# A change to a kernel

A Trainium2 kernel in raw Bass. Each change is traced through the code before it is run; then its result is given, and at the end why.

## The inputs

From the reference program:

~~~python
D_MODEL = 1024
BATCH = 1
SEQ = 256
DEPTH = 2
CHUNK = 64
EPS = 1e-6
HEAD_DIM = 64
ATTN_WIDTH = D_MODEL // 2
ATTN_HEADS = ATTN_WIDTH // HEAD_DIM
ROPE_DIM = HEAD_DIM // 4
ROPE_THETA = 500000.0
IDX_HEADS = 4
IDX_DIM = 64
IDX_SCALE = (IDX_DIM ** -0.5) * (IDX_HEADS ** -0.5)
TOPK_MAX = 256
QBLOCK = 64
CONV_WIDTH = D_MODEL // 2
CONV_GROUPS = 8
CONV_K = 3
N_BRANCH = 2
MLP_HIDDEN = 4 * D_MODEL
PROJ_SIZES = (ATTN_WIDTH, ATTN_WIDTH, ATTN_WIDTH, IDX_HEADS * IDX_DIM, IDX_DIM, IDX_HEADS,
              CONV_WIDTH, CONV_WIDTH, CONV_WIDTH, N_BRANCH * D_MODEL)
IN_COLS = sum(PROJ_SIZES)
DEPTH_2 = 1
N_HEADS_A = 8
N_KV_A = 2
GROUP_A = N_HEADS_A // N_KV_A
N_HEADS_B = 8
WINDOW = 128
WIN_BLOCK = 128
T5_BUCKETS = 32
T5_MAX_DIST = 128
GRID_W = 64
NA_ROWS = 8
NA_COLS = 16
PEER_HEADS = 8
PEER_KEYS = 128
N_EXPERTS = PEER_KEYS * PEER_KEYS
PEER_QDIM = 256
PEER_HALF = PEER_QDIM // 2
PEER_TOPK = 16
PEER_CHUNK = 128
NEG = -1e30
W_QA = N_HEADS_A * HEAD_DIM
def setup_inputs(seed=0):
    out = dict(first_inputs(seed))
    for name, value in second_inputs(seed + 1).items():
        if name != "x":
            out[name + "_2"] = value
    return out
def setup_inputs(seed=0):
    import zlib
    import numpy as np
    out = dict(_drawn_inputs(seed))
    spreads = {}
    factors = {'norm1_g_2': 4.387,
     'sink_a_2': 64.0,
     'out_norm_a_2': 58.667,
     'out_norm_b_2': 51.328,
     'final_g_2': 23.235,
     'norm2_g_2': 13.419}
    for name, (base, spread) in spreads.items():
        noise = np.random.default_rng([zlib.crc32(name.encode()), seed]).standard_normal(out[name].shape)
        drawn = base * np.exp(spread * noise) if base else spread * noise
        out[name] = __import__('jax').numpy.asarray(drawn.astype(out[name].dtype))
    for name, factor in factors.items():
        out[name] = (out[name] * factor).astype(out[name].dtype)
    return out
~~~

## The kernel

This version passes the check below. Parts that the changes do not touch are left out, as marked.

~~~python
import numpy as np
from contextlib import ExitStack
import concourse.bass as bass
from concourse import mybir
F32 = mybir.dt.float32
F32R = mybir.dt.float32r
U32 = mybir.dt.uint32
ALU = mybir.AluOpType
ACT = mybir.ActivationFunctionType
AX = mybir.AxisListType
ENG = mybir.EngineType
P = 128
T, D = 256, 1024
NT, KD = T // P, D // P
LAYERS = 2
H, DH = 8, 64
W = H * DH
KW = W // P
IH = 4
# ... lines 20 to 22 left out
HID = 4 * D
KH = HID // P
# ... lines 25 to 29 left out
PH, PK, PT = 8, 128, 16
BIAS_W = T + P
T5_W = BIAS_W + P
NA_DR = 2 * ROWS - 1
# ... lines 34 to 37 left out
PIECE = 1024
RING = 4
AHEAD = 3
N_LAYER = 60 + 2 * KH
ADA_GROUPS = 6
ADA_RING = 4
ADA_PER_LAYER = ADA_GROUPS // LAYERS
# ... lines 45 to 48 left out
FIRST = PH * SEL_PIECES + RING
# ... lines 50 to 53 left out
    def wait(self, *marks):
        for mark in marks:
            if mark is None:
                continue
            sem, value = mark
            if isinstance(value, int):
                if self.seen.get(sem.name, 0) >= value:
                    continue
                self.seen[sem.name] = value
            self.eng.wait_ge(sem, value)
    def done(self, instruction):
        instruction.then_inc(self.sem, 1)
        self.n += 1
        return self.sem, self.n
    def go(self, marks, method, *args, **kw):
        self.wait(*marks)
        return self.done(method(*args, **kw))
    def restart(self):
        self.n, self.seen = 0, {}
def build(nc, stream, x_in, gains1, gains2, gain_cols, conv_w, w_ada, b_ada, c_cols, kept_in, rope_in, na_mask_in,
          t5_in, t5_hot, rpb_pad, sinks, sub_keys, gain_out, out):
    ctx = ExitStack()
    with ctx:
        def sb(c, name, shape, dt=F32):
            return c.enter_context(nc.sbuf_tensor(name, shape, dt))
        def sem(name):
            return ctx.enter_context(nc.semaphore(name))
# ... lines 81 to 85 left out
        raw = sb(ctx, "raw", [P, RING, PIECE])
        w_hi = sb(ctx, "w_hi", [P, RING, PIECE], F32R)
        w_lo = sb(ctx, "w_lo", [P, RING, PIECE], F32R)
        u_hi = sb(ctx, "u_hi", [P, KD, T], F32R)
        u_lo = sb(ctx, "u_lo", [P, KD, T], F32R)
        a_hi = sb(ctx, "a_hi", [P, 2, T], F32R)
        a_lo = sb(ctx, "a_lo", [P, 2, T], F32R)
        kept = sb(ctx, "kept", [P, 2 * P + PT])
        ident, iota, iota16 = kept[:, 0:P], kept[:, P:2 * P], kept[:, 2 * P:2 * P + PT]
        st = sb(ctx, "st", [P, 10, NT])
        c_col, c_tmp = sb(ctx, "c_col", [P, KD]), sb(ctx, "c_tmp", [P, 2, KD])
        one, one_r = sb(ctx, "one", [P, 1]), sb(ctx, "one_r", [P, 1], F32R)
        c_col = c_col[:, :]
        bank = [ctx.enter_context(nc.psum_tensor(f"bank{i}", [P, 512], F32)) for i in range(8)]
        landed = [sem(f"landed{i}") for i in range(RING)]
        s_hi = sem("s_hi")
        s_split = sem("s_split")
        s_used = sem("s_used")
        s_relu = sem("s_relu")
        s_act = sem("s_act")
        s_kept, s_gain0, s_gain, s_cw, s_rope, s_c = (sem(n) for n in (
            "s_kept", "s_gain0", "s_gain", "s_cw", "s_rope", "s_c"))
        s_t5, s_t5w, s_t5b, s_na, s_gain2, s_sink, s_naw, s_sk = (sem(n) for n in (
# ... lines 109 to 116 left out
        s_free = sem("s_ada_row_free")
        s_ada1, s_ada2 = sem("s_ada_norm1"), sem("s_ada_rest")
        s_x = [sem(f"s_x{i}") for i in range(2 * NT)]
        s_t5r = sem("s_t5r")
        s_t5c = sem("s_t5c")
# ... lines 122 to 132 left out
        PE = Line(nc.tensor, sem("s_pe"))
        AC = Line(nc.scalar, sem("s_ac"))
        VE = Line(nc.vector, sem("s_ve"))
        lines = (PE, AC, VE)
        compute = bass.OrderedEngineSet([ENG.PE, ENG.Activation, ENG.DVE])
        V, S, M, G = nc.vector, nc.scalar, nc.tensor, nc.gpsimd
        at = {"piece": 0, "quads": 0}
        bank_marks = [[None, None], [None, None]]
        def dyn(k):
            return at["quads"] * k
        def split(c):
            s = c % RING
            nc.scalar.wait_ge(landed[s], dyn(16) + 16 * (c // RING + 1))
            if c >= RING:
                nc.scalar.wait_ge(s_used, dyn(RING) + (c - RING + 1))
            nc.scalar.activation(w_hi[:, s, :], raw[:, s, :], ACT.Copy).then_inc(s_hi, 1)
            nc.vector.wait_ge(s_hi, dyn(RING) + (c + 1))
            nc.vector.tensor_tensor(w_lo[:, s, :], raw[:, s, :], w_hi[:, s, :].bitcast(F32),
                                    ALU.subtract).then_inc(s_split, 1)
        def next_piece(last=False):
            c = at["piece"]
            at["piece"] = c + 1
            if not last:
                split(c + AHEAD)
            nc.tensor.wait_ge(s_split, dyn(RING) + (c + 1))
            return c % RING
        def used(instruction):
            instruction.then_inc(s_used, 1)
            return s_used, dyn(RING) + at["piece"]
        def mm3(o, lh, ll, rh, rl, start, stop):
            M.matmul(o, lh, rh, start=start, stop=False, skip_group_check=True)
            M.matmul(o, lh, rl, start=False, stop=False, skip_group_check=True)
            return M.matmul(o, ll, rh, start=False, stop=stop, skip_group_check=True)
        def piece_b(o, rhs_hi, rhs_lo, kt=KD, parts=1, last=False, ready=None):
            s = next_piece(last)
            for part in range(parts):
                for k in range(kt):
                    if ready is not None:
                        PE.wait(*ready[k])
                    col = (part * kt + k) * P
                    i = mm3(o[part], w_hi[:, s, col:col + P], w_lo[:, s, col:col + P],
                            rhs_hi[:, k, :], rhs_lo[:, k, :], k == 0, k == kt - 1)
            return used(i)
        def piece_a(o, lhs, ks, width, first, final):
            s = next_piece()
            for j, k in enumerate(ks):
                for tt in range(NT):
                    lh, ll = (u[:, k, tt * P:(tt + 1) * P] for u in lhs)
                    for n in range(width // 512):
                        col = j * width + n * 512
                        last = final and j == len(ks) - 1
                        i = mm3(o[tt][n], lh, ll, w_hi[:, s, col:col + 512],
                                w_lo[:, s, col:col + 512], first and j == 0, last)
                        if last and width == D:
                            bank_marks[tt][n] = PE.done(i) if tt + n < NT else None
            m = used(i)
            if final and width == D:
                bank_marks[NT - 1][1] = m
            return m
# ... lines 192 to 198 stand in the diff
        def transposes(b, sources, marks):
            take(b)
            PE.wait(*marks)
            for j, src in enumerate(sources):
                i = M.transpose(bank[b][:, j * P:(j + 1) * P], src, ident)
            return PE.done(i)
        def split_bank(src, hi, lo, mark, extra=()):
            m = AC.go((mark, *extra), S.activation, hi, src, ACT.Copy)
            return VE.go((m, mark), V.tensor_tensor, lo, src, hi.bitcast(F32), ALU.subtract), m
        def inverse_root(ss, width, n):
            v = ss[:, 1, 0:n]
            m = VE.go(ss_marks, V.tensor_scalar, v, ss[:, 0, 0:n], 1.0 / width, EPS, ALU.mult, ALU.add)
            return root(ss, n, m)
        def root(ss, n, m):
# ... lines 213 to 216 left out
            VE.wait(m1)
            for _ in range(3):
                m = VE.go((m,), V.tensor_tensor, t, y, y, ALU.mult)
# ... lines 220 to 279 stand in the diff
            return [[bank[0][:, :], bank[1][:, :]], [bank[2][:, :], bank[3][:, :]]]
        SAME_GROUP = [slice(h, h + 2) for h in range(0, H, 2)]
        SAME_PARITY = [slice(h, h + 3, 2) for h in (0, 1, 4, 5)]
        def attention(tt, nk, q, k, v, bias, bias_mark, buf, o, marks, pairs, sink=None):
            p, pt = buf["p"], buf["pt"]
            mx, nm, sm, ri, es = (buf["rows"][:, j, :] for j in range(5))
            for hp in range(H // 2):
                sbank = buf["score_banks"][hp]
                take(sbank)
                PE.wait(*marks)
                for e, h in enumerate(range(H)[pairs[hp]]):
                    i = M.matmul(bank[sbank][:, e * nk:(e + 1) * nk], q(h), k(h), start=True, stop=True,
                                 skip_group_check=True)
                m = PE.done(i)
# ... lines 294 to 300 stand in the diff
            if sink is None:
# ... lines 302 to 362 left out
        xn = sb(ph1, "xn", [P, NT, D])
        space = sb(ph1, "space", [P, 4, D])
        buf = {"p": space[:, 0:2, :].rearrange("p a (h n) -> p (a h) n", n=T),
               "pt": space[:, 2:4, :].rearrange("p a (h n) -> p a h n", n=P),
               "rows": sb(ph1, "rows", [P, 5, H]), "score_banks": (0, 1, 2, 3), "turn_banks": (6, 7)}
        o_sb = sb(ph1, "o_sb", [P, NT, W])
        qT, kT = sb(ph1, "qT", [P, KW, T]), sb(ph1, "kT", [P, KW, T])
        v_sb = sb(ph1, "v_sb", [P, NT, W])
        ph1a = ph1.enter_context(ExitStack())
        gains = sb(ph1a, "gains", [P, 2 * LAYERS, D])
# ... lines 373 to 376 left out
        gate = sb(ph1a, "gate", [P, 2 * KD, T])
        iqT, ikT = sb(ph1a, "iqT", [P, 2, T]), sb(ph1a, "ikT", [P, T])
        iwT, iw = sb(ph1a, "iwT", [P, T]), sb(ph1a, "iw", [P, NT, IH])
        work = sb(ph1a, "work", [P, 2, T])
# ... lines 381 to 386 stand in the diff
        o_hi, o_lo = sb(ph1a, "o_hi", [P, KW, T], F32R), sb(ph1a, "o_lo", [P, KW, T], F32R)
# ... lines 388 to 391 left out
        ada_hi = y_hi[:, :, :].rearrange("p a n -> p (a n)")
# ... lines 393 to 408 stand in the diff
                "a p n -> (a p) n")).then_inc(landed[s], 16)
# ... lines 410 to 414 left out
        hot = buf["p"][0:DH, 0:2, :].rearrange("p a n -> p (a n)")
        t5 = buf["p"][0:DH, 2, 0:H]
        t5_row = buf["p"][0:H, 3:5, :].rearrange("p a n -> p (a n)")
        G.dma_start(hot, t5_hot).then_inc(s_t5, 16)
        G.dma_start(t5, t5_in).then_inc(s_t5, 16)
        G.dma_start(c_col, c_cols).then_inc(s_c, 16)
        G.dma_start(rope[:, :, :].rearrange("p a n -> p (a n)"), rope_in[:, 0:4 * T]).then_inc(s_rope, 16)
# ... lines 422 to 433 stand in the diff
            G.wait_ge(s_used, n)
# ... lines 435 to 456 left out
        def start_ada(layer):
            after_tile(layer * KH + 1)
            for g in range(ADA_PER_LAYER):
                G.dma_start(ada_acc[:, g, :], b_ada[layer * ADA_PER_LAYER + g]).then_inc(s_bada, 16)
        def store_ada(g):
# ... lines 462 to 464 left out
            G.sem_inc(s_free, 1)
        G.sem_inc(s_free, 1)
        start_ada(0)
        for g in range(ADA_PER_LAYER):
            for k in range(KD):
                load_ada(0, g * KD + k)
# ... lines 471 to 491 stand in the diff
                plan = [("iq", iqT, 0, 2), ("ik", ikT, 0, 1), ("k", kT, 0, 2), ("k", kT, 2, 2),
                        ("q", qT, 0, 2), ("q", qT, 2, 2)]
                for n, (name, dst, f, parts) in enumerate(plan):
                    b = 5 - n % 2
                    take(b)
                    for e in range(parts):
                        m = piece_b([bank[b][:, e * T:(e + 1) * T]], *U)
# ... lines 499 to 505 stand in the diff
                take(0), take(1)
                for g in range(KD // 2):
                    m = piece_a([[bank[0][:, :]], [bank[1][:, :]]], U, (2 * g, 2 * g + 1), 512,
                                g == 0, g == KD // 2 - 1)
# ... lines 510 to 516 stand in the diff
                for f in (0, 2):
                    for name in ("cC", "ch"):
                        b = 4 if name == "cC" else 5
                        take(b)
                        piece_b([bank[b][:, 0:T]], *U)
# ... lines 522 to 529 stand in the diff
                                      bank[b][:, :].rearrange("p (a n) -> p a n", a=2),
# ... lines 531 to 535 left out
                for f in (0, 2):
# ... lines 537 to 539 left out
                    for ff in (f, f + 1):
                        m = VE.go((got["prod"], cw_m), V.tensor_scalar, yc[:, ff, :],
                                  prod[:, ff, 0:T], cw[:, ff, 0:1], None, ALU.mult)
# ... lines 543 to 548 stand in the diff
                    m = VE.go((m, m2), V.tensor_tensor, dst, dst, bank[b][:, :], ALU.mult)
# ... lines 550 to 552 left out
                for f in range(0, 2 * KD, 2):
                    b = 4 + (f // 2) % 2
                    take(b)
# ... lines 556 to 565 stand in the diff
                        got["y"] = split_bank(yc[:, cols, :], y_hi[:, cols, :], y_lo[:, cols, :],
                                              y_marks.pop(0))
            def rope_of(name, dst, f, parts, b):
                n = parts * T
                d = dst[:, :] if name == "ik" else dst[:, f:f + 2, :].rearrange("p a n -> p (a n)")
                PE.wait(got[name, f], (s_rope, 32))
                VE.wait((s_rope, 32))
# ... lines 573 to 579 left out
                m = VE.go((m, m1), V.tensor_tensor, d, d, r, ALU.add)
# ... lines 581 to 597 stand in the diff
                rope_of("ik", ikT, 0, 1, 6)
                yield
                for tt in range(NT):
                    nk = (tt + 1) * P
                    PE.wait(got["iq", 0, "r"], got["ik", 0, "r"])
# ... lines 603 to 679 left out
            for g in range(KD // 2):
# ... lines 681 to 689 left out
                m = VE.go((ma, got["gate"], got.get(("cc", e))), V.scalar_tensor_tensor, cc[:, e, :],
                          g0, 1.0, bank[pb][:, :], ALU.add, ALU.mult)
# ... lines 692 to 697 left out
                if g:
# ... lines 699 to 716 stand in the diff
                nc.scalar.activation(relu[:, q, :], bank[4 + q][:, 0:T], ACT.Relu).then_inc(s_relu, 1)
                nc.vector.wait_ge(s_relu, tile + 1)
                nc.vector.tensor_tensor(relu[:, q, :], relu[:, q, :], bank[4 + q][:, 0:T],
                                        ALU.mult).then_inc(s_act, 1)
                nc.vector.wait_ge(s_act, tile * 3 + 1)
                if not first:
                    nc.vector.wait_ge(s_used, m[1] + 1)
                nc.vector.tensor_copy(a_hi[:, q, :], relu[:, q, :]).then_inc(s_act, 1)
# ... lines 725 to 744 stand in the diff
                                  layer * (16 * ADA_PER_LAYER * KD // ADA_RING)
                                  + g * (16 * KD // ADA_RING) + 16 * (k // ADA_RING + 1))
                if k == 0:
                    nc.vector.wait_ge(s_bada, layer * (16 * ADA_PER_LAYER) + 16 * ADA_PER_LAYER)
                else:
                    nc.vector.wait_ge(s_ada, n)
                total = ada_acc[:, bass.ds(g, 1), :].rearrange("p a n -> p (a n)")
                nc.vector.scalar_tensor_tensor(total, ada_raw[:, k % ADA_RING, :], c_act[:, k:k + 1], total,
                                               ALU.mult, ALU.add).then_inc(s_ada, 1)
            def ada_split(g):
# ... lines 755 to 757 left out
                nc.scalar.activation(ada_hi, total, ACT.Copy).then_inc(s_ahi, 1)
                nc.vector.wait_ge(s_ahi, n + 1)
                nc.vector.tensor_tensor(ada_lo, total, ada_hi.bitcast(F32), ALU.subtract).then_inc(s_alo, 1)
            def ada_sum(g):
# ... lines 762 to 772 left out
                nc.scalar.wait_ge(s_free, n + 1)
# ... lines 774 to 776 left out
                i.then_inc(s_row, 1)
# ... lines 778 to 814 stand in the diff
        gate1 = sb(ph1b, "gate1", [P, D])
# ... lines 816 to 818 left out
        mx_hi, mx_lo = sb(ph1b, "mx_hi", [P, KD, T], F32R), sb(ph1b, "mx_lo", [P, KD, T], F32R)
# ... lines 820 to 829 left out
        og, junk = sb(ph1b, "og", [P, 2, W]), sb(ph1b, "junk", [P, 2, W])
# ... lines 831 to 835 left out
        row = H * NA_DR * P
# ... lines 837 to 861 left out
        for j, g in ((2, 3), (3, 4)):
# ... lines 863 to 870 stand in the diff
        def modulated_to_u(src, marks, scaled, j):
            ready, late = [], []
            VE.wait(scaled)
# ... lines 874 to 876 left out
            for g in range(KD // 2):
# ... lines 878 to 880 left out
                for e in range(2):
# ... lines 882 to 887 left out
                    if len(late) > 1:
                        lower_tile(*late.pop(0))
# ... lines 890 to 911 stand in the diff
        m = VE.go((m,), V.tensor_scalar, st[:, 4, :], st[:, 9, :], 1.0 / D, None, ALU.mult)
# ... lines 913 to 915 left out
        for tt in range(NT):
# ... lines 917 to 919 left out
        U = (u_hi, u_lo)
        r1_mark = root(st2, NT, m1)
        for tt in range(NT):
# ... lines 923 to 931 left out
        def unit(tt, kind, q, k, v, bias, bias_mark, o, ready, order, turn_banks, limit=None):
# ... lines 933 to 1041 left out
        def project():
# ... lines 1043 to 1075 left out
            for tt in range(NT):
                mv = AC.go((m,), S.activation, v_sb[:, tt, :], bank[4 + tt][:, :], ACT.Copy)
# ... lines 1078 to 1080 left out
        def branch_scales(kind):
            marks = [got["squares", kind, tt] for tt in range(NT)]
# ... lines 1083 to 1093 stand in the diff
            for n in range(2):
# ... lines 1095 to 1108 left out
        for n, _ in enumerate(main):
# ... lines 1110 to 1123 left out
        next(b0, None)
# ... lines 1125 to 1137 stand in the diff
        for tt in range(NT):
            m = VE.go((m,), V.tensor_scalar, xn[:, tt, :], x[:, tt, :], st[:, 3, tt:tt + 1], None, ALU.mult)
        h2_ready = modulated_to_u(xn, (m,), scaled, 1)
        AC.wait(x_marks[NT - 1][1])
        S.dma_start(x_dram.rearrange("t p d -> p t d"), x[:, :, :]).then_inc(s_park, 16)
        ph1.close()
        Z = sb(ctx, "Z", [P, PK * T])
# ... lines 1145 to 1192 left out
        CH = Line(nc.vector, s_chain)
# ... lines 1194 to 1395 left out
        def expert_down(q, tile, first=False, last=False, more=True):
            if more:
                weighted(1 - q, tile + 1, dyn(RING) + at["piece"])
# ... lines 1399 to 1406 left out
        acc = [[bank[0][:, :], bank[1][:, :]], [bank[2][:, :], bank[3][:, :]]]
# ... lines 1408 to 1410 left out
        quads, piece = at["quads"], at["piece"]
# ... lines 1412 to 1418 left out
        xr = Z[:, 0:NT * D].rearrange("p (t n) -> p t n", t=NT)
        g2, gf = Z[:, NT * D:(NT + 1) * D], Z[:, (NT + 1) * D:(NT + 2) * D]
        yo = Z[:, (NT + 2) * D:(2 * NT + 2) * D].rearrange("p (t n) -> p t n", t=NT)
# ... lines 1422 to 1428 left out
        VE.wait((s_back, 48))
        S.wait_ge(s_back, 48)
        marks = [[None, None], [None, None]]
        for tt in range(NT):
            for n in range(2):
                cols = slice(n * 512, (n + 1) * 512)
                m1 = VE.go((m,), V.tensor_tensor, yo[:, tt, cols], bank[2 * tt + n][:, :], g2[:, cols],
# ... lines 1436 to 1443 stand in the diff
                m1 = VE.go((m,), V.scalar_tensor_tensor, yo[:, tt, cols], xr[:, tt, cols],
                           st[:, 3, tt:tt + 1], gf[:, cols], ALU.mult, ALU.mult)
                nc.sync.wait_ge(*m1)
                nc.sync.dma_start(out[tt * P:(tt + 1) * P, cols], yo[:, tt, cols]).then_inc(s_out, 16)
# ... lines 1448 to 1463 left out
    parts = []
    cuts = np.cumsum([W, W, W, IH * DH, DH, IH, W, W, W, 2 * D])
    for l in range(LAYERS):
        q, k, v, iq, ik, iw, cb, cc, ch, g = np.split(a["w_in"][l], cuts[:-1], axis=1)
        parts += [pieces_b(np.concatenate([iw, np.zeros((D, P - IH), np.float32)], 1)), pieces_b(iq),
                  pieces_b(np.concatenate([ik, ik], 1)), pieces_b(k), pieces_b(q), pieces_v(v)]
        cc, ch = pieces_b(cc), pieces_b(ch)
# ... lines 1471 to 1488 left out
    row = np.arange(P, dtype=np.float32)
# ... lines 1490 to 1513 left out
    hot = np.zeros((DH, T5_W), np.float32)
    inside = n <= WINDOW
    hot[bucket[inside], np.arange(T5_W)[inside]] = 1.0
# ... lines 1517 to 1527 left out
    t5 = np.zeros((DH, H), np.float32)
# ... lines 1529 to 1561 left out
~~~

## The check

Each version is built for the chip and then run in the instruction-level simulator with its race detector on. The run must end, and the outputs must be finite and agree with the reference within bounds. A version can fail by a data race, a semaphore race, a deadlock, NaN or inf, wrong values, a read of memory that it has not written, or a refusal by the build. The simulator fills memory that was never written with NaN and refuses most reads of bytes that still belong to an earlier tile.

## Change 1, to the kernel above

~~~diff
--- before.py
+++ after.py
@@ -192,7 +192,7 @@
         def run(steps):
             for _ in steps:
                 pass
-        ss_marks, norm_late, scales = [], [], [None]
+        ss_marks, norm_late, junk_mark = [], [], [None]
         free = {}
         def take(i):
             PE.wait(*free.get(i, ()))
@@ -220,60 +220,89 @@
                 m = VE.go((m,), V.tensor_tensor, t, t, minus_half, ALU.mult)
                 m = VE.go((m,), V.scalar_tensor_tensor, y, t, 1.5, y, ALU.add, ALU.mult)
             return m
-        def row_scales(x, junk, marks):
-            for tt in range(NT):
-                for n in range(2):
-                    cols = slice(n * 512, (n + 1) * 512)
-                    m = AC.go((marks[tt][n],), S.activation, junk[:, tt, cols], x[:, tt, cols],
-                              ACT.Square, accum_out=st[:, 5 + n, tt:tt + 1])
-                yield
+        def squares(src, junk, row, marks, tt):
+            for n in range(2):
+                cols = slice(n * 512, (n + 1) * 512)
+                m = AC.go((marks[tt][n], junk_mark[0]), S.activation, junk, src[:, tt, cols], ACT.Square,
+                          accum_out=st[:, row + n, tt:tt + 1])
+                junk_mark[0] = m
+            return m
+        def token_roots(m):
             m = VE.go((m,), V.tensor_tensor, st[:, 0, :], st[:, 5, :], st[:, 6, :], ALU.add)
             ss_marks[:] = [m]
-            scales[:] = [inverse_root(st, D, NT)]
-            yield
-        def norm_to_u(x, xn, gain, marks, shift=None):
-            yield from row_scales(x, xn, marks)
-            yield from scaled_to_u(x, xn, gain, shift)
-        def scaled_to_u(x, xn, gain, shift=None):
-            r = scales[0]
+            return inverse_root(st, D, NT)
+        def add_chunk(x, tt, n, scale=None):
+            b = 2 * tt + n
+            cols = x[:, tt, n * 512:(n + 1) * 512]
+            if scale is None:
+                m = VE.go((bank_marks[tt][n],), V.tensor_tensor, cols, cols, bank[b][:, :], ALU.add)
+            else:
+                m = VE.go((bank_marks[tt][n], scale[1]), V.scalar_tensor_tensor, cols, bank[b][:, :],
+                          scale[0][:, tt:tt + 1], cols, ALU.mult, ALU.add)
+            free[b] = (m,)
+            return m
+        def gain_chunk(x, gain, tt, n, *marks):
+            cols = slice(n * 512, (n + 1) * 512)
+            return VE.go(marks, V.tensor_tensor, xn[:, tt, cols], x[:, tt, cols], gain[:, cols], ALU.mult)
+        def turn_chunk(tt, n, m, ready):
+            b = (6, 7, 0, 1)[2 * tt + n]
+            i = transposes(b, [xn[:, tt, k * P:(k + 1) * P] for k in range(4 * n, 4 * n + 4)], (m, (s_kept, 16)))
+            rows = slice(tt * P, (tt + 1) * P)
+            m1 = AC.go((i,), S.activation, u_hi[:, 4 * n:4 * n + 4, rows],
+                       bank[b][:, :].rearrange("p (k n) -> p k n", k=4), ACT.Copy)
+            norm_late.append((b, n, rows, m1, i, ready))
+        def lower_next():
+            b, n, rows, m1, i, ready = norm_late.pop(0)
+            m = VE.go((m1, i), V.tensor_tensor, u_lo[:, 4 * n:4 * n + 4, rows],
+                      bank[b][:, :].rearrange("p (k n) -> p k n", k=4),
+                      u_hi[:, 4 * n:4 * n + 4, rows].bitcast(F32), ALU.subtract)
+            free[b] = (m1, m)
+            for k in range(4 * n, 4 * n + 4):
+                ready[k] += (m1, m)
+        def held_pieces(count, lhs, acc, halfway, late):
+            c, slots = at["piece"], []
             for tt in range(NT):
-                for g in range(KD // 4):
-                    cols = slice(g * 512, (g + 1) * 512)
-                    m = VE.go((r,), V.scalar_tensor_tensor, xn[:, tt, cols], x[:, tt, cols],
-                              st[:, 3, tt:tt + 1], gain[:, cols], ALU.mult, ALU.mult)
-                    if shift is not None:
-                        m = VE.go((m,), V.tensor_tensor, xn[:, tt, cols], xn[:, tt, cols],
-                                  shift[:, cols], ALU.add)
-                    b = (6, 7, 0, 1)[2 * tt + g]
-                    t = transposes(b, [xn[:, tt, k * P:(k + 1) * P] for k in range(4 * g, 4 * g + 4)],
-                                   (m,))
-                    rows = slice(tt * P, (tt + 1) * P)
-                    m1 = AC.go((t,), S.activation, u_hi[:, 4 * g:4 * g + 4, rows],
-                               bank[b][:, :].rearrange("p (k n) -> p k n", k=4), ACT.Copy)
-                    pending = (b, g, rows, m1, t)
-                    norm_late.append(pending)
-                    if len(norm_late) > 2:
-                        lower(*norm_late.pop(0))
-                    yield
-            while norm_late:
-                m2 = lower(*norm_late.pop(0))
-            PE.wait(m1, m2)
-        def lower(b, g, rows, m1, t):
-            dst = u_lo[:, 4 * g:4 * g + 4, rows]
-            m = VE.go((m1, t), V.tensor_tensor, dst, bank[b][:, :].rearrange("p (k n) -> p k n", k=4),
-                      u_hi[:, 4 * g:4 * g + 4, rows].bitcast(F32), ALU.subtract)
-            free[b] = (m1, m)
-            return m
-        def add_to_x(x):
-            out_marks = [[None, None], [None, None]]
-            for tt in range(NT):
-                for n in range(2):
-                    b = 2 * tt + n
-                    cols = x[:, tt, n * 512:(n + 1) * 512]
-                    m = VE.go((bank_marks[tt][n],), V.tensor_tensor, cols, cols, bank[b][:, :], ALU.add)
-                    free[b] = (m,)
-                    out_marks[tt][n] = m
-            return out_marks
+                for j in range(count):
+                    if tt == 0:
+                        if j == 0:
+                            slots.append(next_piece())
+                        else:
+                            at["piece"] += 1
+                            nc.tensor.wait_ge(s_split, dyn(RING) + (c + j + 1))
+                            slots.append((c + j) % RING)
+                    lh, ll = lhs(j, tt)
+                    for n in range(2):
+                        cols = slice(n * 512, (n + 1) * 512)
+                        i = mm3(acc[tt][n], lh, ll, w_hi[:, slots[j], cols], w_lo[:, slots[j], cols],
+                                False, j == count - 1)
+                        if j == count - 1 and tt + n < NT:
+                            bank_marks[tt][n] = PE.done(i)
+                    if tt == NT - 1:
+                        i.then_inc(s_used, 1)
+                        if j < count - 1:
+                            split(c + AHEAD + 1 + j)
+                        if j == count - 2:
+                            late()
+                if tt == 0:
+                    halfway()
+            bank_marks[NT - 1][1] = (s_used, dyn(RING) + (c + count))
+        def added_and_gained(count, lhs, acc, x, gain, scale=None):
+            ready, marks, gained = [() for _ in range(KD)], [[None, None], [None, None]], {}
+            def tile(tt, n):
+                marks[tt][n] = add_chunk(x, tt, n, scale)
+                gained[tt, n] = gain_chunk(x, gain, tt, n, marks[tt][n])
+            held_pieces(count, lhs, acc, lambda: (tile(0, 0), tile(0, 1)),
+                        lambda: turn_chunk(0, 0, gained[0, 0], ready))
+            turn_chunk(0, 1, gained[0, 1], ready)
+            lower_next()
+            tile(1, 0)
+            turn_chunk(1, 0, gained[1, 0], ready)
+            lower_next()
+            tile(1, 1)
+            lower_next()
+            turn_chunk(1, 1, gained[1, 1], ready)
+            lower_next()
+            return ready, marks
         def acc_banks():
             for b in range(4):
                 take(b)
@@ -294,7 +323,7 @@
                 m = VE.go((m, *bias_mark, buf.get("p_free")), V.scalar_tensor_tensor,
                           p[:, pairs[hp], 0:nk],
                           bank[sbank][:, 0:2 * nk].rearrange("p (a n) -> p a n", a=2),
-                          DH ** -0.5, bias(pairs[hp]), ALU.mult, ALU.add)
+                          rm[:, 2, tt:tt + 1], bias(pairs[hp]), ALU.mult, ALU.add)
                 free[sbank] = (m,)
                 if hp % 2:
                     yield
@@ -381,6 +410,8 @@
         score, sbias = sb(ph1a, "score", [P, NT, T]), sb(ph1a, "sbias", [P, NT, T])
         top8 = sb(ph1a, "top8", [P, 8])
         rot = sb(ph1a, "rot", [P, 2, 2 * T])
+        R, R2 = sb(ph1a, "R", [P, T])[:, :], sb(ph1a, "R2", [P, T])[:, :]
+        rm = sb(ph1a, "rm", [P, 4, NT])
         cc = sb(ph1a, "cc", [P, 2, 2 * T])
         prod = sb(ph1a, "prod", [P, KW, T + TAPS - 1])
         yc = sb(ph1a, "yc", [P, KW, T])
@@ -393,16 +424,21 @@
         ada_lo = y_lo[:, :, :].rearrange("p a n -> p (a n)")
         ada_row = o_sb[0:1, :, :].rearrange("p a n -> p (a n)")
         c_act = c_tmp[:, 1, :]
-        for tt in range(NT):
-            for n in range(2):
-                cols = slice(n * 512, (n + 1) * 512)
-                nc.sync.dma_start(x[:, tt, cols], x_in[tt * P:(tt + 1) * P, cols]).then_inc(
-                    s_x[2 * tt + n], 16)
+        def load_x(tt, n):
+            cols = slice(n * 512, (n + 1) * 512)
+            nc.sync.dma_start(x[:, tt, cols], x_in[tt * P:(tt + 1) * P, cols]).then_inc(s_x[2 * tt + n], 16)
+        def load_first(s):
+            nc.sync.dma_start(raw[:, s, :], stream[s]).then_inc(landed[s], 16)
+        load_x(0, 0)
         nc.sync.dma_start(gains[:, 0, :], gains1[0:1, :].partition_broadcast(P).rearrange(
             "p a n -> p (a n)")).then_inc(s_gain0, 16)
         nc.sync.dma_start(kept[:, :], kept_in).then_inc(s_kept, 16)
-        for s in range(RING):
-            nc.sync.dma_start(raw[:, s, :], stream[s]).then_inc(landed[s], 16)
+        load_x(1, 0)
+        load_first(0)
+        load_x(0, 1)
+        load_x(1, 1)
+        for s in range(1, RING):
+            load_first(s)
         def load_piece(i, s):
             nc.sync.wait_ge(s_split, i * RING + (s + 1 - RING))
             nc.sync.dma_start(raw[:, s, :], stream[bass.ds(i * RING + s, 1), :, :].rearrange(
@@ -422,12 +458,6 @@
         G.dma_start(turn[:, :], rope_in[:, 4 * T:4 * T + P]).then_inc(s_rope, 16)
         G.dma_start(cw_all[:, :, :], conv_w).then_inc(s_cw, 16)
         nc.vector.memset(prod[:, :, 0:TAPS - 1], 0.0)
-        run(row_scales(x, xn, [[(x_sem, 16) for x_sem in s_x[2 * tt:2 * tt + 2]] for tt in range(NT)]))
-        VE.wait((s_gain0, 16), *[(x_sem, 16) for x_sem in s_x])
-        PE.wait((s_kept, 16))
-        t = PE.go(((s_t5, 32),), M.matmul, bank[7][0:H, :], t5, hot, start=True, stop=True)
-        V.wait_ge(*t)
-        V.tensor_copy(t5_row, bank[7][0:H, :]).then_inc(s_t5c, 1)
         G.wait_ge(s_t5c, 1)
         G.dma_start(t5_dram.rearrange("a (h n) -> (a h) n", h=H), t5_row).then_inc(s_t5w, 16)
         def after_piece(n):
@@ -471,21 +501,29 @@
             if g:
                 store_ada(g - 1)
         store_ada(ADA_PER_LAYER - 1)
-        for c in range(AHEAD):
+        x_marks = [[(s_x[2 * tt + n], 16) for n in range(2)] for tt in range(NT)]
+        u_ready = [() for _ in range(KD)]
+        for n in range(2):
+            for tt in range(NT):
+                m = gain_chunk(x, gains[:, 0, :], tt, n, (s_gain0, 16), x_marks[tt][n])
+                turn_chunk(tt, n, m, u_ready)
+                if n or tt:
+                    lower_next()
+            if n == 0:
+                split(0)
+        lower_next()
+        for c in range(1, AHEAD):
             split(c)
-        m = AC.go(((s_c, 16),), S.activation, c_tmp[:, 0, :], c_col, ACT.Sigmoid)
-        VE.go((m, (s_c, 16)), V.tensor_tensor, c_act, c_tmp[:, 0, :], c_col, ALU.mult)
         m = VE.go((), V.memset, one[:, :], 1.0)
         m = VE.go((m,), V.tensor_copy, one_r[:, :], one[:, :])
         for layer in range(LAYERS):
-            run(scaled_to_u(x, xn, gains[:, layer, :]))
             cw_m = VE.go(((s_cw, 16),), V.tensor_copy, cw[:, :, :].rearrange("p a b -> p (a b)"),
                          cw_all[:, layer, :])
             U = (u_hi, u_lo)
             got = {}
             def main_part():
                 take(4)
-                m = piece_b([bank[4][:, 0:T]], *U)
+                m = piece_b([bank[4][:, 0:T]], *U, ready=u_ready)
                 got["iwT"] = AC.go((m,), S.activation, iwT[0:32, :], bank[4][0:32, 0:T], ACT.Copy)
                 free[4] = (got["iwT"],)
                 yield
@@ -499,7 +537,12 @@
                         if e < parts - 1:
                             yield
                     d = dst[:, :] if name == "ik" else dst[:, f:f + 2, :].rearrange("p a n -> p (a n)")
-                    m = AC.go((m,), S.activation, d, bank[b][:, 0:parts * T], ACT.Copy)
+                    if name in ("ik", "k"):
+                        m = VE.go((m, got["R"]), V.tensor_tensor, d.rearrange("p (a n) -> p a n", a=parts),
+                                  bank[b][:, 0:parts * T].rearrange("p (a n) -> p a n", a=parts),
+                                  R.unsqueeze(1).to_broadcast([P, parts, T]), ALU.mult)
+                    else:
+                        m = AC.go((m,), S.activation, d, bank[b][:, 0:parts * T], ACT.Copy)
                     free[b] = (m,)
                     got[name, f] = m
                     yield
@@ -510,7 +553,8 @@
                     if g < KD // 2 - 1:
                         yield
                 for tt in range(NT):
-                    mv = AC.go((m,), S.activation, v_sb[:, tt, :], bank[tt][:, :], ACT.Copy)
+                    mv = AC.go((m, got["rm"]), S.activation, v_sb[:, tt, :], bank[tt][:, :], ACT.Copy,
+                               scale=rm[:, 0, tt:tt + 1])
                     free[tt] = (mv,)
                 got["v"] = mv
                 yield
@@ -522,8 +566,10 @@
                         yield
                         m = piece_b([bank[b][:, T:2 * T]], *U)
                         if name == "cC":
-                            mc = AC.go((m, got.get("prod")), S.activation, cc[:, 0, :], bank[b][:, :],
-                                       ACT.Copy)
+                            mc = VE.go((m, got["R"], got.get("prod")), V.tensor_tensor,
+                                       cc[:, 0, :].rearrange("p (a n) -> p a n", a=2),
+                                       bank[b][:, :].rearrange("p (a n) -> p a n", a=2),
+                                       R2.unsqueeze(1).to_broadcast([P, 2, T]), ALU.mult)
                             free[b] = (mc,)
                         else:
                             m = VE.go((m, mc), V.tensor_tensor, prod[:, f:f + 2, TAPS - 1:],
@@ -543,6 +589,7 @@
                         for j in range(1, TAPS):
                             m = VE.go((m,), V.scalar_tensor_tensor, yc[:, ff, :], prod[:, ff, j:j + T],
                                       cw[:, ff, j:j + 1], yc[:, ff, :], ALU.mult, ALU.add)
+                        m = VE.go((m,), V.tensor_tensor, yc[:, ff, :], yc[:, ff, :], R, ALU.mult)
                     yield
                     m2 = piece_b([bank[b][:, T:2 * T]], *U)
                     dst = yc[:, f:f + 2, :].rearrange("p a n -> p (a n)")
@@ -556,10 +603,17 @@
                     piece_b([bank[b][:, 0:T]], *U)
                     yield
                     m = piece_b([bank[b][:, T:2 * T]], *U)
-                    m = AC.go((m,), S.activation, gate[:, f:f + 2, :].rearrange("p a n -> p (a n)"),
-                              bank[b][:, :], ACT.Tanh, scale=0.5)
+                    m = VE.go((m,), V.tensor_tensor, gate[:, f:f + 2, :],
+                              bank[b][:, :].rearrange("p (a n) -> p a n", a=2),
+                              R.unsqueeze(1).to_broadcast([P, 2, T]), ALU.mult)
                     free[b] = (m,)
+                    m = AC.go((m,), S.activation, gate[:, f:f + 2, :], gate[:, f:f + 2, :], ACT.Tanh, scale=0.5)
                     got["gate"] = m
+                    if layer == 0 and f == 0:
+                        m = AC.go(((s_c, 16),), S.activation, c_tmp[:, 0, :], c_col, ACT.Tanh, scale=0.5)
+                        m = VE.go((m, (s_c, 16)), V.scalar_tensor_tensor, c_act, c_tmp[:, 0, :], 1.0, c_col,
+                                  ALU.add, ALU.mult)
+                        VE.go((m,), V.tensor_scalar, c_act, c_act, 0.5, None, ALU.mult)
                     yield
                     if f in (2, 4):
                         cols = slice(f - 2, f)
@@ -581,17 +635,45 @@
                 got["rot", b] = m
                 got[name, f, "r"] = m
             def side_part():
-                for _ in range(4):
-                    yield
+                for tt in range(NT):
+                    m = squares(x, work[:, :, :].rearrange("p a n -> p (a n)"), 5, x_marks, tt)
+                yield
+                m = token_roots(m)
+                VE.go((m,), V.tensor_copy, rm[:, 0, :], st[:, 3, :])
+                VE.go((m,), V.tensor_tensor, rm[:, 1, :], st[:, 3, :], st[:, 3, :], ALU.mult)
+                got["rm"] = VE.go((m,), V.tensor_scalar, rm[:, 2, :], st[:, 3, :], DH ** -0.5, None, ALU.mult)
+                diag = score[:, 0, :].rearrange("p (t n) -> p t n", t=NT)
+                for tt in range(NT):
+                    m = VE.go((got["rm"],), V.tensor_scalar, diag[:, tt, :], ident, rm[:, 0, tt:tt + 1],
+                              None, ALU.mult)
+                yield
+                take(6)
+                PE.wait(m)
+                for tt in range(NT):
+                    i = M.matmul(bank[6][:, tt * P:(tt + 1) * P], one[:, 0:1].to_broadcast([P, P]),
+                                 diag[:, tt, :], start=True, stop=True, skip_group_check=True)
+                t = PE.done(i)
+                m = VE.go((t,), V.tensor_copy, R, bank[6][:, 0:T])
+                got["R"] = VE.go((m,), V.tensor_tensor, R2, R, R, ALU.mult)
+                free[6] = (m,)
+                yield
+                if layer == 0:
+                    take(7)
+                    t = PE.go(((s_t5, 32),), M.matmul, bank[7][0:H, :], t5, hot, start=True, stop=True)
+                    V.wait_ge(*t)
+                    V.tensor_copy(t5_row, bank[7][0:H, :]).then_inc(s_t5c, 1)
+                    free[7] = ((s_t5c, 1),)
+                yield
                 take(6)
                 PE.wait(got["iwT"])
                 for tt in range(NT):
                     i = M.transpose(bank[6][:, tt * 32:tt * 32 + 32], iwT[0:32, tt * P:(tt + 1) * P],
                                     ident[0:32, 0:32])
                 t = PE.done(i)
-                iw_m = VE.go((t,), V.tensor_scalar, iw[:, :, :],
-                             bank[6][:, 0:64].rearrange("p (t n) -> p t n", t=2)[:, :, 0:IH],
-                             DH ** -0.5 * IH ** -0.5, None, ALU.mult)
+                for tt in range(NT):
+                    iw_m = VE.go((t, got["rm"]), V.tensor_scalar, iw[:, tt, :],
+                                 bank[6][:, tt * 32:tt * 32 + IH], rm[:, 1, tt:tt + 1],
+                                 DH ** -0.5 * IH ** -0.5, ALU.mult, ALU.mult)
                 free[6] = (iw_m,)
                 rope_of("iq", iqT, 0, 2, 7)
                 yield
@@ -699,18 +781,21 @@
                     split_merged(g - 1)
             split_merged(KD // 2 - 1)
             acc = acc_banks()
-            for k in range(KD):
+            held = 3
+            for k in range(KD - held):
                 PE.wait(*u_marks[k // 2])
-                piece_a(acc, U, (k,), D, k == 0, k == KD - 1)
-            m = add_to_x(x)
+                piece_a(acc, U, (k,), D, k == 0, False)
+            PE.wait(*u_marks[-1], *u_marks[-2])
             VE.wait((s_gain, 48))
-            run(norm_to_u(x, xn, gains[:, LAYERS + layer, :], m))
+            u_ready, x_marks = added_and_gained(
+                held, lambda j, tt: [u[:, KD - held + j, tt * P:(tt + 1) * P] for u in U], acc, x,
+                gains[:, LAYERS + layer, :])
             acc = acc_banks()
             take(4), take(5), take(6), take(7)
             def up(q, tile, first=False):
                 if not first:
                     nc.tensor.wait_ge(s_act, (tile - 2) * 3 + 1)
-                m = piece_b([bank[4 + q][:, 0:T]], *U)
+                m = piece_b([bank[4 + q][:, 0:T]], *U, ready=u_ready if first and q == 0 else None)
                 nc.scalar.wait_ge(*m)
                 if not first:
                     nc.scalar.wait_ge(s_act, (tile - 2) * 3 + 3)
@@ -725,20 +810,15 @@
                 nc.vector.wait_ge(s_act, tile * 3 + 2)
                 nc.vector.tensor_tensor(a_lo[:, q, :], relu[:, q, :], a_hi[:, q, :].bitcast(F32),
                                         ALU.subtract).then_inc(s_act, 1)
-            def down(q, tile, first, last):
+            def down(q, tile, first):
                 nc.tensor.wait_ge(s_act, tile * 3 + 3)
                 s = next_piece()
                 for tt in range(NT):
                     for n in range(2):
                         i = mm3(acc[tt][n], a_hi[:, q, tt * P:(tt + 1) * P],
                                 a_lo[:, q, tt * P:(tt + 1) * P], w_hi[:, s, n * 512:(n + 1) * 512],
-                                w_lo[:, s, n * 512:(n + 1) * 512], first, last)
-                        if last:
-                            bank_marks[tt][n] = PE.done(i) if tt + n < NT else None
-                m = used(i)
-                if last:
-                    bank_marks[NT - 1][1] = m
-                return m
+                                w_lo[:, s, n * 512:(n + 1) * 512], first, False)
+                return used(i)
             def ada_piece(g, k):
                 n = layer * (ADA_PER_LAYER * KD) + g * KD + k
                 nc.vector.wait_ge(s_wada[k % ADA_RING],
@@ -778,37 +858,40 @@
             tile0 = layer * KH
             up(0, tile0 + 0, True)
             up(1, tile0 + 1, True)
+            for tt in range(NT):
+                m = squares(x, work[:, :, :].rearrange("p a n -> p (a n)"), 5, x_marks, tt)
+            m = token_roots(m)
+            m = VE.go((m,), V.tensor_tensor, rm[:, 3, :], st[:, 3, :], st[:, 3, :], ALU.mult)
+            mlp_scale = (rm[:, 3, :], m)
             for q in range(2):
                 up(q, tile0 + 2 + q)
-                down(q, tile0 + q, q == 0, False)
+                down(q, tile0 + q, q == 0)
             base = at["piece"]
             quads = at["quads"]
             with nc.Fori(0, ADA_PER_LAYER, engines=compute) as g:
                 at["quads"], at["piece"] = quads + g * (2 * KD // RING), base
                 for k in range(KD):
                     up(k % 2, tile0 + g * KD + (4 + k))
-                    if k < KD - 1:
-                        ada_piece(g, k)
-                    down(k % 2, tile0 + g * KD + (2 + k), False, False)
+                    for n in {0: (0, 1), 1: (2, 3)}.get(k, (k + 2,) if k < KD - 2 else ()):
+                        ada_piece(g, n)
+                    down(k % 2, tile0 + g * KD + (2 + k), False)
                     if k == KD - 2:
-                        ada_piece(g, KD - 1)
                         ada_split(g)
                 ada_sum(g)
             at["quads"], at["piece"] = quads, base + ADA_PER_LAYER * KD * 2
             for n in range(ADA_PER_LAYER * KD, KH - 4):
                 up(n % 2, tile0 + 4 + n)
-                down(n % 2, tile0 + 2 + n, False, False)
-            for q in range(2):
-                m = down(q, tile0 + KH - 2 + q, False, q == 1)
+                down(n % 2, tile0 + 2 + n, False)
+            nc.tensor.wait_ge(s_act, (tile0 + KH) * 3)
             for b in (4, 5):
                 free[b] = ((s_act, (layer + 1) * KH * 3),)
             for b in (6, 7):
                 free[b] = ((s_row, (layer + 1) * ADA_PER_LAYER),)
-            m = add_to_x(x)
+            last_downs = (2, lambda j, tt: [a[:, j, tt * P:(tt + 1) * P] for a in (a_hi, a_lo)], acc)
+            nc.scalar.wait_ge(s_free, (layer + 1) * ADA_PER_LAYER + 1)
             if layer < LAYERS - 1:
-                run(row_scales(x, xn, m))
-            nc.scalar.wait_ge(s_free, (layer + 1) * ADA_PER_LAYER + 1)
-            assert at["piece"] == (layer + 1) * N_LAYER
+                u_ready, x_marks = added_and_gained(*last_downs, x, gains[:, layer + 1, :], mlp_scale)
+                assert at["piece"] == (layer + 1) * N_LAYER
         ph1a.close()
         ph1b = ph1.enter_context(ExitStack())
         gains_b = sb(ph1b, "gains_b", [P, 2, D])
@@ -863,8 +946,6 @@
             load_column(j, g, s_ada2)
         ada_norm1, ada_rest = (s_ada1, 16 * 2), (s_ada2, 16 * 3)
         got = {}
-        space_lo = space[:, 0:2, :]
-        space_hi = space[:, 2:4, :]
         def column_scale(j, side):
             return VE.go((side, (s_gain2, 32)), V.scalar_tensor_tensor, acol[:, 2 * j + 1, :],
                          acol[:, 2 * j + 1, :], 1.0, gcol[:, j, :], ALU.add, ALU.mult)
@@ -890,22 +971,20 @@
                 free[b] = (m,)
             lower_tile(*late.pop(0))
             return ready
-        def squares(src, junk, row, marks, tt):
+        space_lo = [space[:, 0, 0:512], space[:, 2, 0:512]]
+        scaled = column_scale(0, ada_norm1)
+        x_marks, g_marks = [[None, None], [None, None]], [[None, None], [None, None]]
+        def sums_of(tt):
             for n in range(2):
                 cols = slice(n * 512, (n + 1) * 512)
-                m = AC.go((marks[tt][n],), S.activation, junk[:, tt, cols], src[:, tt, cols], ACT.Square,
-                          accum_out=st[:, row + n, tt:tt + 1])
-            return m
-        x_marks = m
-        scaled = column_scale(0, ada_norm1)
-        g_marks = [[None, None], [None, None]]
-        for tt in range(NT):
-            for n in range(2):
-                cols = slice(n * 512, (n + 1) * 512)
+                x_marks[tt][n] = add_chunk(x, tt, n, mlp_scale)
                 g_marks[tt][n] = VE.go((x_marks[tt][n], (s_gain2, 32)), V.tensor_tensor, xn[:, tt, cols],
                                        x[:, tt, cols], gains_b[:, 0, cols], ALU.mult)
-            m = squares(x, space_lo, 5, x_marks, tt)
-            m = squares(xn, space_hi, 7, g_marks, tt)
+            squares(x, space_lo[0], 5, x_marks, tt)
+            return squares(xn, space_lo[1], 7, g_marks, tt)
+        held_pieces(*last_downs, lambda: sums_of(0), lambda: None)
+        m = sums_of(1)
+        assert at["piece"] == LAYERS * N_LAYER
         m1 = VE.go((m,), V.tensor_tensor, st[:, 0, :], st[:, 5, :], st[:, 6, :], ALU.add)
         m = VE.go((m,), V.tensor_tensor, st[:, 9, :], st[:, 7, :], st[:, 8, :], ALU.add)
         m1 = VE.go((m1,), V.tensor_scalar, st2[:, 1, :], st[:, 0, :], 1.0 / D, EPS, ALU.mult, ALU.add)
@@ -1083,11 +1162,11 @@
             m = VE.go(marks, V.tensor_scalar, sst[:, kind, 1, :], sst[:, kind, 0, :], 1.0 / W, EPS,
                       ALU.mult, ALU.add)
             return root(sst[:, kind, :, :], NT, m)
-        def out_pieces(kind):
+        def out_pieces(kind, held=0):
             acc = acc_banks()
             for tt in range(NT):
                 PE.wait(*got["mixed", kind, tt])
-            for k in range(kind * KW, (kind + 1) * KW):
+            for k in range(kind * KW, (kind + 1) * KW - held):
                 piece_a(acc, (mx_hi, mx_lo), (k,), D, k % KW == 0, k % KW == KW - 1)
                 yield
         def add_branch(kind, r, tt):
@@ -1125,13 +1204,17 @@
         add_branch(0, r_a, 1)
         for u in (b1, b0, b1):
             run(u)
-        run(out_pieces(1))
+        held = 3
+        run(out_pieces(1, held))
         r_b = branch_scales(1)
         scaled = column_scale(1, ada_rest)
-        for tt in range(NT):
+        def branch_sums(tt):
             add_branch(1, r_b, tt)
-        for tt in range(NT):
-            m = squares(x, space_lo, 5, x_marks, tt)
+            return squares(x, space_lo[0], 5, x_marks, tt)
+        held_pieces(held, lambda j, tt: [u[:, KD - held + j, tt * P:(tt + 1) * P] for u in (mx_hi, mx_lo)],
+                    [[bank[0][:, :], bank[1][:, :]], [bank[2][:, :], bank[3][:, :]]],
+                    lambda: branch_sums(0), lambda: None)
+        m = branch_sums(1)
         m = VE.go((m,), V.tensor_tensor, st[:, 0, :], st[:, 5, :], st[:, 6, :], ALU.add)
         ss_marks[:] = [m]
         m = inverse_root(st, D, NT)
@@ -1436,8 +1519,9 @@
                            ALU.mult)
                 marks[tt][n] = VE.go((m1,), V.tensor_tensor, xr[:, tt, cols], xr[:, tt, cols],
                                      yo[:, tt, cols], ALU.add)
-        run(row_scales(xr, yo, marks))
-        m = scales[0]
+        for tt in range(NT):
+            m = squares(xr, Z[:, (2 * NT + 2) * D:(2 * NT + 2) * D + 512], 5, marks, tt)
+        m = token_roots(m)
         for tt in range(NT):
             for n in range(2):
                 cols = slice(n * 512, (n + 1) * 512)
~~~

### Trace

1. Hunks in order.
   - `junk_mark` replaces `scales`.
   - `row_scales`, `norm_to_u`, `scaled_to_u`, `lower` and `add_to_x` go. `squares`, `token_roots`, `add_chunk`, `gain_chunk`, `turn_chunk`, `lower_next`, `held_pieces` and `added_and_gained` come (banks 0-3, 6, 7; `s_used`, `s_split`; u, xn, x).
   - `attention`: the constant `DH ** -0.5` becomes `rm[:, 2, tt:tt + 1]`.
   - `R`, `R2`, `rm` are allocated in `ph1a`.
   - Load order of x and the first pieces changes. The t5 matmul moves into `side_part`.
   - The row scale is applied after the projections (k, ik, v, cC, yc, gate, iw, scores).
   - The merge and the last downs use `held_pieces`; the MLP gets `mlp_scale`.
   - After `ph1a.close()`: `sums_of`, `held_pieces(*last_downs, ...)`, `branch_sums`.
   - The tail uses `squares` with a Z scratch.

2. Ring accounting in `held_pieces`, count 3, first piece c. `next_piece()` splits c+3. For j = 1, 2 PE waits `s_split` for c+1 and c+2, both split earlier. In the second token tile, `i.then_inc(s_used, 1)` raises the count to c+1, then `split(c + AHEAD + 1 + j)` is split(c+4), whose ACT wait is c+4-4+1 = c+1. Then j = 1 gives split(c+5), wait c+2. The next ordinary piece c+3 splits c+6, so none is skipped or repeated. With count 2, c+3 and c+4 are split and piece c+2 then splits c+5. This closes.

3. Can the held loop deadlock? `halfway` puts VE work waiting on `bank_marks[0][n]` ahead of VE's half of split(c+4). Those marks come from PE's first token pass, which needs only pieces up to c+2. `late` puts ACT behind transposes that PE reaches after j = count-2, and the ACT split of that piece precedes it. No cycle.

4. Does `turn_chunk(0, 0)` overwrite u while merge matmuls still read it? It writes k 0..3, rows 0..127; the remaining held matmuls read k = 7, rows 128..255. Earlier readers are before the transposes on PE, and the Trainium skill's TensorE page says matmuls start and complete in program order; ACT waits on the transpose mark. `turn_chunk(0, 1)` comes after the whole held loop. Closed.

5. Accumulation flags: `held_pieces` passes start False. The merge's first start is in `piece_a` at k == 0; the MLP's is `down(q, tile0 + q, q == 0)`. The last `j == count - 1` sets stop. Closed.

6. Algebra of the delayed scale r. k and ik get R, v gets `rm[:, 0]`. iw gets r squared, covering its own r and that of raw iq inside a positive relu. cC times R2 covers both cC and ch; yc gets R to stand for cB's; gate gets R before Tanh. Relu squared gives r squared, which is `rm[:, 3]`. Scores get r/8 by query row. In the first two layers all agree. `c_act` through Tanh(c/2) is c(1+tanh)/2, which equals c times sigmoid.

7. Build order of `got["R"]`: main reaches the ik copy in its fourth step; side writes R in its third. The driver is left out, but the old four empty yields of side are replaced by four filled ones, so later uses keep their place. The matmul for R waits on `diag`, a later VE mark than the memset of `one`. The broadcast operand is fp32 SBUF with a zero free step; the Trainium skill does not state a rule against it.

8. The junk buffer: `work[:, :, :]` is 512 columns, matching a half row. ACT writes are chained by `junk_mark`; VE users of `work` follow `token_roots(m)`. Reads of x in `squares` precede `mlp_scale`, which `add_chunk` waits on. Closed. In the tail, Z columns 6144 to 6655 lie inside PK*T = 32768.

9. The ada order: k = 0 does (0, 1), k = 1 does (2, 3), k = 2..5 does 4..7, then `ada_split` at k = 6. All eight once.

10. Where does `rm` live? `rm = sb(ph1a, "rm", [P, 4, NT])`. `ph1a.close()` follows the layer loop, then `gains_b`, `gate1`, `mx_hi` and others are allocated from `ph1b`. Yet `sums_of` calls `add_chunk(x, tt, n, mlp_scale)` with `rm[:, 3, :]` after that. The bytes have been handed back; whether a `ph1b` tensor covers them, and with what loading, depends on left-out lines. Printed `ph1a` sizes place `rm` tens of KiB in, behind gains (16 KiB) and gate (16 KiB). The printed `ph1b` tensors gains_b, gate1, mx_hi, mx_lo, og, junk come to 36 KiB, plus unseen ones. Possible hazard, not certain.

11. Who else calls `attention`? It is defined with `sink=None`, uses five rows including `es`, and `buf`, with `rows`, `space`, `qT`, `kT` and `v_sb`, is allocated in `ph1`, not `ph1a`. Sinks exist only among the second program's inputs (`sink_a_2`). `unit(tt, kind, q, k, v, bias, bias_mark, o, ready, order, turn_banks, limit=None)` carries many of the same arguments. Its body is left out, but the design points to `attention` serving the second program too.

12. In that case the second program's scores are multiplied by `rm[:, 2, tt:tt + 1]` and not by 1/8. The last write to `rm[:, 2]` is in layer 1's `side_part`: layer 1's input r times 1/8. No printed line rewrites `rm` for `ph1b`, and `project` and `unit` show no change that would take the scale off q. The values would be another norm's r, or bytes of a `ph1b` tensor. Either way scores are wrong by a per-row factor, giving finite but wrong softmax weights. If the unit has its own score code, this closes and only step 10 remains.

13. Weighing. Ring, flags, algebra and orders close. The open places are the two uses of `rm` beyond `ph1a`: the shared `attention` scale, wrong on every schedule if the unit calls it, and the late `mlp_scale` read. The deciding lines are left out, so the forecast is not certain. Wrong values are the likeliest; a race or stale-bytes report from overlaid `ph1b` loads is second.

Verdict before the run: it gives wrong values (chance of passing: 40 in 100).

### Result

The version read memory that it had not written, or went out of bounds.

~~~text
RuntimeError: Attempt to read data for sbuf tensor rm (id: 44) accessed memory that's potentially conflicting with
  - bias_b (line 78, 
~~~

## Trying a fix

Step 10 found it: `rm` (id 44), allocated in `ph1a`, is read after `ph1a.close()`; the cut message names `bias_b`, likely a `ph1b` tensor. `rm` has to outlive `ph1a`. Step 12's scores need the constant again, and `junk_mark` is cleared in case a left-out `restart` resets its count.

~~~diff
--- before.py
+++ after.py
@@ -324,5 +324,5 @@
                           p[:, pairs[hp], 0:nk],
                           bank[sbank][:, 0:2 * nk].rearrange("p (a n) -> p a n", a=2),
-                          rm[:, 2, tt:tt + 1], bias(pairs[hp]), ALU.mult, ALU.add)
+                          score_scale(tt), bias(pairs[hp]), ALU.mult, ALU.add)
                 free[sbank] = (m,)
                 if hp % 2:
@@ -398,4 +398,5 @@
         qT, kT = sb(ph1, "qT", [P, KW, T]), sb(ph1, "kT", [P, KW, T])
         v_sb = sb(ph1, "v_sb", [P, NT, W])
+        rm = sb(ph1, "rm", [P, 4, NT])
         ph1a = ph1.enter_context(ExitStack())
         gains = sb(ph1a, "gains", [P, 2 * LAYERS, D])
@@ -412,5 +413,5 @@
         rot = sb(ph1a, "rot", [P, 2, 2 * T])
         R, R2 = sb(ph1a, "R", [P, T])[:, :], sb(ph1a, "R2", [P, T])[:, :]
-        rm = sb(ph1a, "rm", [P, 4, NT])
+        score_scale = lambda tt: rm[:, 2, tt:tt + 1]
         cc = sb(ph1a, "cc", [P, 2, 2 * T])
         prod = sb(ph1a, "prod", [P, KW, T + TAPS - 1])
@@ -894,4 +895,5 @@
                 assert at["piece"] == (layer + 1) * N_LAYER
         ph1a.close()
+        score_scale = lambda tt: DH ** -0.5
         ph1b = ph1.enter_context(ExitStack())
         gains_b = sb(ph1b, "gains_b", [P, 2, D])
@@ -1520,4 +1522,5 @@
                 marks[tt][n] = VE.go((m1,), V.tensor_tensor, xr[:, tt, cols], xr[:, tt, cols],
                                      yo[:, tt, cols], ALU.add)
+        junk_mark[0] = None
         for tt in range(NT):
             m = squares(xr, Z[:, (2 * NT + 2) * D:(2 * NT + 2) * D + 512], 5, marks, tt)
~~~

Allocated in `ph1` before `ph1a` opens, `rm` keeps its bytes through the late `mlp_scale` reads. The second program's scores, if they use `attention`, get the constant they had before. Clearing `junk_mark` drops a wait on an old count; the tail's writes stay chained. New risk is small: 32 bytes more beside `ph1b`. Left-out load gates could still race the later last downs or `work`, so a hidden second fault is the main doubt. Chance of passing: 72 in 100.

The patched version passed the check.

The pass confirms that `rm` in `ph1` cures the lifetime fault; the patched version was not run on a chip. The `score_scale` and `junk_mark[0] = None` hunks guess at left-out lines, and no run tested either alone. "Step 12's scores need the constant again" is therefore not proven. The patch keeps the deferred work and every overlap of change 1. The message does not say which late read of `rm` was refused: the one through `mlp_scale`, or one through `attention` if the second program calls it. Moving `rm` to `ph1` covers both.

## Why change 1 failed

The check decides the case: a tensor must keep its bytes until its last read, and the simulator refuses most reads of bytes that belong to another tensor. The mark in `mlp_scale` orders the read after the write of `rm`; it does not keep the bytes.

Before the change there was neither `rm` nor a deferred scale: `add_to_x(x)` ran inside the loop with plain additions. On a chip (not run), harm depends on whether `bias_b`, or another tensor on the bytes of `rm`, is written before the read.

The trace in hindsight. Step 10 found the place, then called it a "Possible hazard, not certain", because overlap depended on lines left out, and step 13 put it second. A deferred read after `ph1a.close()`, with `ph1b` allocations in between, pointed to a refused read, whatever the values.

Steps 11 and 12 put another fault first: that `unit` calls `attention` and picks up `rm[:, 2, tt:tt + 1]`. This rested on a partly shared argument list, the `sink` argument and `buf` being held in `ph1`. The patched version gives later calls the constant, so its pass does not show whether such calls exist. The score factor stays a guess. Step 12 also says that either way the scores would be finite but wrong; had `unit` read bytes of a `ph1b` tensor through `rm`, the check would have refused that read instead of going on to compare values.

Step 10's 36 KiB is right for the tensors it lists. The `ph1a` tensors printed before `rm` come to about 48 KiB, so the 36 KiB alone do not reach `rm`; it takes tensors that are not printed, of which `bias_b` is likely one.

To carry over. When a change defers work past the close of an allocation scope, list every tensor the deferred code reads, including those held in tuples and closures, and check that each was allocated in a scope still open at the read, or that nothing allocated since the close takes its bytes before that read.
